# A change to a kernel

A Trainium2 kernel in Tile. Each change is traced through the code before it is run; then its result is given, and at the end why.

## The inputs

From the reference program:

~~~python
D_MODEL = 1024
BATCH = 1
SEQ = 1024
DEPTH = 1
HEAD_DIM = 64
D_ATTN = D_MODEL // 2
D_RWKV = D_MODEL - D_ATTN
D_MIX = D_ATTN + D_RWKV
N_ATTN_HEADS = D_ATTN // HEAD_DIM
N_RWKV_HEADS = D_RWKV // HEAD_DIM
DILATED_BRANCHES = ((128, 1), (512, 4), (2048, 16))
Q_BLOCK = 128
LORA_DECAY = 32
LORA_AAA = 32
LORA_MV = 32
LORA_GATE = 96
D_FF = 4 * D_MODEL
NORM_EPS = 1e-6
GN_EPS = 64e-5
N_SHIFT = 3 * D_RWKV + LORA_DECAY + LORA_AAA + LORA_GATE
N_COLS_FIRST = 3 * D_ATTN + N_SHIFT
N_COLS_REST = N_COLS_FIRST + LORA_MV
kernel_name = "hybrid_dilated_attn_rwkv7_sandwich"
_drawn_inputs = setup_inputs
def setup_inputs(seed: int = 0) -> dict:
    key = jax.random.key(seed)
    ks = iter(jax.random.split(key, 40))
    f32 = jnp.float32
    nrm = lambda shape, scale: jax.random.normal(next(ks), shape, f32) * scale
    gain = lambda shape: 1.0 + nrm(shape, 0.05)
    L1 = DEPTH - 1
    return {
        "x": nrm((BATCH, SEQ, D_MODEL), 1.0),
        "norm_mix_pre": gain((DEPTH, D_MODEL)),
        "norm_mix_post": gain((DEPTH, D_MODEL)),
        "norm_ffn_pre": gain((DEPTH, D_MODEL)),
        "norm_ffn_post": gain((DEPTH, D_MODEL)),
        "w_in_first": nrm((D_MODEL, N_COLS_FIRST), D_MODEL ** -0.5),
        "w_in_rest": nrm((L1, D_MODEL, N_COLS_REST), D_MODEL ** -0.5),
        "mu_shift": jax.random.uniform(next(ks), (DEPTH, N_SHIFT), f32),
        "mu_shift_mv": jax.random.uniform(next(ks), (L1, LORA_MV), f32),
        "attn_out_gain": gain((DEPTH, D_ATTN)),
        "decay_w0": jax.random.uniform(next(ks), (DEPTH, D_RWKV), f32, -5.0, 0.0),
        "decay_up": nrm((DEPTH, LORA_DECAY, D_RWKV), 0.5 * LORA_DECAY ** -0.5),
        "aaa_a0": nrm((DEPTH, D_RWKV), 0.1),
        "aaa_up": nrm((DEPTH, LORA_AAA, D_RWKV), 0.5 * LORA_AAA ** -0.5),
        "mv_v0": nrm((L1, D_RWKV), 0.5),
        "mv_up": nrm((L1, LORA_MV, D_RWKV), 0.5 * LORA_MV ** -0.5),
        "gate_up": nrm((DEPTH, LORA_GATE, D_RWKV), LORA_GATE ** -0.5),
        "k_k": 0.85 + nrm((DEPTH, D_RWKV), 0.1),
        "k_a": 1.0 + nrm((DEPTH, D_RWKV), 0.1),
        "r_k": nrm((DEPTH, N_RWKV_HEADS, HEAD_DIM), 0.1),
        "gn_w": gain((DEPTH, D_RWKV)),
        "gn_b": nrm((DEPTH, D_RWKV), 0.02),
        "w_out": nrm((DEPTH, D_MIX, D_MODEL), D_MIX ** -0.5),
        "w_ffn_up": nrm((DEPTH, D_MODEL, D_FF), D_MODEL ** -0.5),
        "w_ffn_down": nrm((DEPTH, D_FF, D_MODEL), D_FF ** -0.5),
    }
def setup_inputs(seed=0):
    import zlib
    import numpy as np
    out = dict(_drawn_inputs(seed))
    spreads = {}
    factors = {'decay_up': 5.252, 'aaa_a0': 3.836, 'gn_w': 3.302, 'gn_b': 8.0}
    for name, (base, spread) in spreads.items():
        noise = np.random.default_rng([zlib.crc32(name.encode()), seed]).standard_normal(out[name].shape)
        drawn = base * np.exp(spread * noise) if base else spread * noise
        out[name] = __import__('jax').numpy.asarray(drawn.astype(out[name].dtype))
    for name, factor in factors.items():
        out[name] = (out[name] * factor).astype(out[name].dtype)
    return out
~~~

## The kernel

This version passes the check below. Parts that the changes do not touch are left out, as marked.

~~~python
import math
import numpy as np
import concourse.bass as bass
import concourse.tile as tile
from concourse import mybir
F32 = mybir.dt.float32
F32R = mybir.dt.float32r
I32 = mybir.dt.int32
AF = mybir.ActivationFunctionType
OP = mybir.AluOpType
AX = mybir.AxisListType
PSUM = bass.MemoryType.PSUM
DRAM = bass.MemoryType.DRAM
P = 128
S = 1024
D = 1024
KB = D // P
NH = 8
DH = 64
CH = 64
DFF = 4 * D
NORM_EPS = 1e-6
GN_EPS = 64e-5
# ... lines 24 to 30 stand in the diff
PC_W0, PC_A0, PC_KK, PC_KA, PC_RK, PC_N = 34, 38, 42, 46, 50, 54
CC_ID, CC_BONE, CC_MASK, CC_MK32, CC_MN, CC_N = 0, 128, 130, 258, 322, 386
def hybrid_kernel(tc, x, par, cst, strip, win, wup_lora, gup, gnwb, grow, wout, wup, wdown, out, dbg=None):
    nc = tc.nc
    PE, V, A, G = nc.tensor, nc.vector, nc.scalar, nc.gpsimd
    dbg = dbg or {}
    def mm(o, lhsT, rhs, start=True, stop=True):
        return PE.matmul(o, lhsT, rhs, start=start, stop=stop, skip_group_check=True)
    def mm3(o, lh, ll, rh, rl, start, stop):
        mm(o, lh, rh, start, False)
        mm(o, ll, rh, False, False)
        mm(o, lh, rl, False, stop)
    with (
        tc.tile_pool(name="const", bufs=1) as cp,
        tc.tile_pool(name="stage", bufs=2) as stg,
        tc.tile_pool(name="small", bufs=2) as sm,
        tc.tile_pool(name="psum", bufs=2, space=PSUM) as ps,
        tc.tile_pool(name="dram", bufs=1, space=DRAM) as dp,
    ):
        c = cp.tile([P, CC_N], F32, name="cst")
        pr = cp.tile([P, PC_N], F32, name="par")
        ident = c[:, CC_ID:CC_ID + 128]
        bone = c[:, CC_BONE:CC_BONE + 2]
        mask = c[:, CC_MASK:CC_MASK + 128].rearrange("p (a t) -> p a t", a=2)
        def rsqrt(y, xin, n, nm, tg=""):
            p = xin.shape[0]
            ti = sm.tile([P, 16], I32, name=f"rsi_{nm}", tag="rsi" + tg)[:p, :n]
            m = sm.tile([P, 16], F32, name=f"rsm_{nm}", tag="rsm" + tg)[:p, :n]
            V.tensor_scalar(ti, xin.bitcast(I32), 1, None, op0=OP.logical_shift_right)
            V.tensor_scalar(y.bitcast(I32), ti, -1, MAGIC, op0=OP.mult, op1=OP.add)
            for _ in range(3):
                V.tensor_tensor(m, y, y, OP.mult)
                V.scalar_tensor_tensor(m, m, -0.5, xin, OP.mult, OP.mult)
                V.scalar_tensor_tensor(y, m, 1.5, y, OP.add, OP.mult)
        eps = cp.tile([P, 1], F32, name="eps")
        V.memset(eps, NORM_EPS)
        eps1 = cp.tile([P, 1], F32, name="eps1")
        A.activation(eps1, eps, AF.Sqrt)
        def rstd1(y, ssum, nm):
            sq_, v_, m = (sm.tile([P, 1], F32, name=f"r1{c_}_{nm}", tag="r1" + c_, bufs=4) for c_ in "svm")
            A.activation(sq_, ssum, AF.Sqrt, scale=1.0 / D, bias=eps)
            V.tensor_scalar(v_, ssum, -0.5 / D, -0.5 * NORM_EPS, op0=OP.mult, op1=OP.add)
            V.reciprocal(y, sq_)
            V.tensor_tensor(m, y, y, OP.mult)
            V.tensor_tensor(m, m, v_, OP.mult)
            V.scalar_tensor_tensor(y, m, 1.5, y, OP.add, OP.mult)
        r_d = dp.tile([S, 512], F32, name="r_d")
        a_d = dp.tile([S, 512], F32, name="a_d")
        g_d = dp.tile([S, 512], F32, name="g_d")
        x_d = dp.tile([S, D], F32, name="x_d")
        u_d = [dp.tile([P, 16 * 512], F32, name=f"u_d{i}") for i in range(7)]
        t_d = dp.tile([2, 512, S], F32, name="t_d")
# ... lines 83 to 97 left out
        def load_w(src, nm, E=nc.sync):
            raw = stg.tile([P, KB, P], F32, name=f"wr_{nm}", tag="wr", bufs=3)
            E.dma_start(raw, src)
            hi = stg.tile([P, KB, P], F32R, name=f"wh_{nm}", tag="wh")
            lo = stg.tile([P, KB, P], F32R, name=f"wl_{nm}", tag="wl")
            A.activation(hi, raw, AF.Copy)
            return raw, hi, lo
        wslab = lambda i: win[i].rearrange("p (k m) -> p k m", k=KB)
        def proj_mm(nm, hf, hi, lo):
            pz = ps.tile([P, 512], F32, name=f"z_{nm}_{hf}", tag="z")
            ts = slice(hf * 512, hf * 512 + 512)
            for k in range(KB):
                mm3(pz, hi[:, k, :], lo[:, k, :], hT[:, 0, k, ts], hT[:, 1, k, ts], k == 0, k == KB - 1)
            return pz
        def proj(nm, blk, evac):
            raw, hi, lo = load_w(wslab(blk), nm)
            G.tensor_tensor(lo, raw, hi.bitcast(F32), OP.subtract)
            for hf in range(2):
                evac(hf, proj_mm(nm, hf, hi, lo))
# ... lines 117 to 119 left out
        zl = l0.tile([P, S], F32, name="zl")
        z2 = l0.tile([32, S + 1], F32, name="z2")
        with tc.tile_pool(name="xin", bufs=1, side="right") as xp:
# ... lines 123 to 131 left out
            def norm_x(t):
# ... lines 133 to 143 left out
                for q in range(2):
                    tag = ("w", "w") if t % 2 == 0 else ("a", "b")
                    pt = ps.tile([P, 4, P], F32, name=f"xT{t}_{q}", tag=tag[q], bufs=2 if tag[q] == "w" else 1)
                    for b in range(4):
                        kb = 4 * q + b
                        PE.transpose(pt[:, b, :], xt[:, kb * P:(kb + 1) * P], ident)
                    qs = slice(4 * q, 4 * q + 4)
                    A.activation(hT[:, 0, qs, tt], pt, AF.Copy)
                    V.tensor_tensor(hT[:, 1, qs, tt], pt, hT[:, 0, qs, tt].bitcast(F32), OP.subtract)
            def shift_evac(dst, pz, hf, mu, mu_1, carry, o=0):
                A.activation(dst[:, o:o + 512], pz, AF.Copy, scale=mu_1)
# ... lines 155 to 162 left out
            for hf in range(2):
                pg = ps.tile([P, 512], F32, name=f"gp{hf}", tag="z")
                mm(pg, one, gpre[0:1, hf * 512:hf * 512 + 512])
# ... lines 166 to 182 left out
            def low1(hf):
                shift_evac(zl, proj_mm("L1", hf, hi1, lo1), hf, pr[:, PC_MUL:PC_MUL + 1], mu1[:, 12:13], cl, hf * 512)
            def low2(hf):
                pz = ps.tile([P, 512], F32, name=f"z_L2_{hf}", tag="z")
                ts = slice(hf * 512, hf * 512 + 512)
                for k in range(KB):
                    for q in range(2):
                        mm(pz, hi2[:, k, :], hT[:, q, k, ts], k == 0 and q == 0, k == KB - 1 and q == 1)
                zt = xp.tile([32, 512], F32, name=f"zt{hf}", tag="zt")
                A.activation(zt, pz[32:64, :], AF.Copy)
# ... lines 193 to 200 left out
            shift_evac(zl, pz, 0, pr[:, PC_MUL:PC_MUL + 1], mu1[:, 12:13], cl)
# ... lines 202 to 227 left out
            A.activation(th, zl[0:32], AF.Tanh)
            V.tensor_copy(xa0, zl[32:64])
            for dst, src in ((TW, th), (TA, xa0)):
                for r in (0, 64):
                    A.activation(dst[r:r + 32], src, AF.Copy)
# ... lines 233 to 255 left out
        def lora():
# ... lines 257 to 261 left out
            A.activation(sg[0:32], sg[0:32], AF.Tanh, scale=0.5)
            A.activation(sg[64:128], zl[64:128], AF.Tanh, scale=0.5)
            V.tensor_scalar(sg[0:32], sg[0:32], 0.5, 0.5, op0=OP.mult, op1=OP.add)
            V.tensor_scalar(sg[64:128], sg[64:128], 0.5, 0.5, op0=OP.mult, op1=OP.add)
            A.activation(sgh, sg, AF.Copy)
# ... lines 267 to 269 left out
            for b in range(4):
                for q, T_ in ((0, TW), (1, TA)):
                    tl2 = lp.tile([P, S], F32, name=f"tl{b}_{q}", tag="tl2", bufs=2)
                    for hf in range(2):
                        pw = ps.tile([P, 512], F32, name=f"pw_{b}_{q}_{hf}", tag="w")
                        mm(pw, LU[:, q, b * P:(b + 1) * P], T_[:, hf * 512:hf * 512 + 512])
                        A.activation(tl2[:, hf * 512:hf * 512 + 512], pw, AF.Tanh, scale=0.5, bias=w0h[:, 4 * q + b:4 * q + b + 1])
# ... lines 277 to 281 left out
                    out_.append((t_d[q, b * P:(b + 1) * P, :], tl2))
                    if len(out_) > 1:
                        nc.sync.dma_start(*out_.pop(0))
                    yield 0.5, 1.5
            yield 0.0, 3.0
            nc.sync.dma_start(*out_.pop(0))
        def gate():
            for t in range(8):
# ... lines 290 to 293 left out
                A.activation(go, pg, AF.Copy)
                nc.scalar.dma_start(g_d[t * P:(t + 1) * P, :], go)
                yield 0.7, 0.7
# ... lines 297 to 302 left out
        R = {}
        own = (slice(0, 64), slice(64, 128))
        lo, hi = own
# ... lines 306 to 308 left out
        def t5(name, tag, bufs=1):
            return R["p"].tile([P, 512], F32, name=name, tag=tag, bufs=bufs)
        def bank(name, tag, shape=(P, 8, 64), bufs=1):
            return ps.tile(list(shape), F32, name=name, tag=tag, bufs=bufs)
        def norms(p):
            pst = bank(f"pst{p}", "a", (P, 512))
            for f in range(2):
                k_ = KR[4 + p, f]
                sq = t5(f"sq{p}_{f}", "Rt", 2)
                A.activation(sq, k_, AF.Square, scale=pr[:, PC_KK + p:PC_KK + p + 1])
                for t in range(4):
                    mm(pst[:, 8 * f + 2 * t:8 * f + 2 * t + 2], sq[:, t * P:(t + 1) * P], bone)
# ... lines 321 to 324 left out
            yield 2.0, 4.0
        def load_pair(p):
            IN[p] = [R["p"].tile([P, 4, 512], F32, name=f"in{p}_{f}", tag="T1", bufs=2) for f in range(2)]
# ... lines 328 to 330 left out
            yield 0.0, 0.0
        def pre_pair(p):
            col = lambda base: pr[:, base + p:base + p + 1]
            PcL, BON, n2, T = R["PcL"], R["BON"], N2.pop(p), IN.pop(p)
            for f in range(2):
                T[f] = [KR[4 + p, f], T[f][:, 0], T[f][:, 1], KR[p, f]]
            pn = [bank(f"pn{p}_{f}", "bc"[f], (P, 512)) for f in range(2)]
            for f in range(2):
                nb = t5(f"nb{p}_{f}", ("bv", "ysq")[f])
                V.tensor_copy(c8(nb), bc(n2[:, 8 * f:8 * f + 8], 64))
                for t in range(4):
                    PE.transpose(pn[f][:, t * P:(t + 1) * P], nb[:, t * P:(t + 1) * P], ident)
            yield 0.8, 5.0
            N = Ns[p] = R["p"].tile([P, 16, 64], F32, name=f"N{p}", tag="N", bufs=2)
            AB, Pts = [], []
            for f in range(2):
                k_, cum, tha, r_ = T[f]
                Pt = R["p"].tile([P, 8, 65], F32, name=f"P{p}_{f}", tag=("P", "gw0")[f])
                Pts.append(Pt)
                G.memset(Pt[:, :, 0:1], 1.0)
                A.activation(Pt[:, :, 1:65], c8(cum), AF.Exp, scale=-DECAY)
                A.activation(cum, cum, AF.Exp, scale=DECAY)
            for f in range(2):
# ... lines 354 to 357 left out
                ar = R["p"].tile([P, 8, 2, 64], F32, name=f"ar{p}_{f}", tag="HV", bufs=2)
                bk = R["p"].tile([P, 8, 2, 64], F32, name=f"bk{p}_{f}", tag=("AR", "K3")[f])
                AB.append((ar, bk))
# ... lines 361 to 363 left out
                pN = bank(f"pN{p}_{f}", "w", bufs=2)
                for cc in range(8):
                    for h in range(2):
                        mm(pN[own[h], cc], bk[own[h], cc, 0, :], ar[own[h], cc, 0, :])
                V.tensor_tensor(N[:, 8 * f:8 * f + 8], pN, maskn.unsqueeze(1).to_broadcast([P, 8, 64]), OP.mult)
                yield 1.0, (3.0, 2.5)[f]
            for h in range(2):
                nc.sync.dma_start(d_full(n_d[p % 2], h), N[own[h]])
            for f in range(2):
                k_, cum, tha, r_ = T[f]
                ar, bk = AB[f]
                for h in range(2):
                    gcopy(PcL[:, 8 * f:8 * f + 8, p, h], Pts[f][own[h], :, 64])
                G.tensor_tensor(ar[:, :, 1, :], c8(r_), Pts[f][:, :, 1:65], OP.mult)
                km = t5(f"km{p}_{f}", ("bv", "ysq")[f])
                A.activation(km, tha, AF.Identity, scale=ka2[:, p:p + 1], bias=ka2[:, 4 + p:5 + p])
# ... lines 380 to 382 left out
            yield 0.0, 4.0, f"N{p}"
            pb = bank(f"pb{p}", "a", (P, 512))
            for f in range(2):
                for t in range(4):
                    mm(pb[:, 8 * f + 2 * t:8 * f + 2 * t + 2], T[f][3][:, t * P:(t + 1) * P], bone)
            V.tensor_copy(BON[:, :, p, :], pb[:, 0:16].rearrange("p (t h) -> p t h", h=2))
            yield 1.8, 1.0, f"B{p}"
            for f, (ar, bk) in enumerate(AB):
                for d, src in ((ar_d, ar), (bk_d, bk)):
                    for c_ in range(2):
                        nc.sync.dma_start(d[4 * f:4 * f + 4, :, c_, p, :].rearrange("t n m -> n t m"),
                                          src[:, c_::2].rearrange("p t s m -> p t (s m)"))
            yield 0.0, 0.0
        def subst(p):
            nd, zd = n_d[p % 2], z_d[p % 2]
            Gp = R["p"].tile([P, 272], F32, name=f"G{p}", tag="G")
            Zp = R["p"].tile([P, 272], F32, name=f"Zt{p}", tag="Zt")
            Gt, Zt = (t[:, 0:256].rearrange("p (i j) -> p i j", j=16) for t in (Gp, Zp))
            Gb, Zb = (t.rearrange("p (b x) -> p b x", b=2)[:, :, 0:128].rearrange("p b (i j) -> p b i j", j=16) for t in (Gp, Zp))
            nc.sync.dma_start(Gt, d_blk(nd))
            G.memset(Zp, 0.0)
            G.memset(Zp[:, 0:256:17], 1.0)
            V.tensor_copy(Zp[:, 1:255:17], Gp[:, 1:255:17])
            tmp = R["p"].tile([P, 512], F32, name=f"tmp{p}", tag="HX")
# ... lines 407 to 420 left out
            yield 0.0, 16.0
            nc.sync.dma_start(d_blk(zd), Zt)
            yield 0.0, 3.0
        def merge(p):
            N, zd = Ns.pop(p), z_d[p % 2]
            t16 = lambda nm, tag, bufs=1: R["p"].tile([P, 16, 64], F32, name=f"{nm}{p}", tag=tag, bufs=bufs)
            Z, X, W = t16("Z", "Z"), t16("X", "VU"), t16("W", "Zq", 2)
            for h in range(2):
                nc.sync.dma_start(Z[own[h]], d_full(zd, h))
            V.transpose(fl(X), fl(Z))
            yield 0.0, 4.0
            for f in range(2):
                fs = slice(8 * f, 8 * f + 8)
                pu = bank(f"qu1_{p}_{f}", "bc"[f])
                for cc in range(8):
                    for h in (0, 64):
                        mm(pu[h:h + 64, cc], N[h:h + 64, 8 * f + cc], X[h:h + 64, 8 * f + cc])
                A.activation(W[:, fs], pu, AF.Copy)
            yield 2.4, 1.5
            for f in range(2):
                fs = slice(8 * f, 8 * f + 8)
                pu = bank(f"qu2_{p}_{f}", "bc"[f])
                for cc in range(8):
                    for h in (0, 64):
                        mm(pu[h:h + 64, cc], W[h:h + 64, 8 * f + cc], Z[h:h + 64, 8 * f + cc])
                V.copy_predicated(Z[:, fs], mk32.unsqueeze(1).to_broadcast([P, 8, 64]), pu)
            V.transpose(fl(X), fl(Z))
            yield 2.4, 4.0
            pu = bank(f"qu3_{p}", "b", (P, 16, 32))
            for cc in range(16):
                for h in (0, 64):
                    mm(pu[h + 32:h + 64, cc], N[h:h + 32, cc, 32:64], X[h:h + 32, cc, 0:32])
            for h in (0, 64):
                A.activation(W[h + 32:h + 64, :, 0:32], pu[h + 32:h + 64], AF.Copy)
            yield 1.4, 1.8
            pu = bank(f"qu4_{p}", "c", (P, 16, 32))
            for cc in range(16):
                for h in (0, 64):
                    mm(pu[h + 32:h + 64, cc], Z[h + 32:h + 64, cc, 32:64], W[h + 32:h + 64, cc, 0:32])
            for h in (0, 64):
                A.activation(X[h + 32:h + 64, :, 0:32], pu[h + 32:h + 64], AF.Copy)
            yield 1.1, 2.0
            for h in range(2):
                for c_ in range(2):
                    nc.sync.dma_start(zp_d[:, :, c_, p, h, :].rearrange("n r m -> r n m"), X[own[h], c_::2])
            yield 0.0, 0.0
        def unit_ld(n):
            ar = R["p"].tile([P, 2, 4, 2, 64], F32, name=f"AR{n}", tag="AR")
            k3 = R["p"].tile([P, 2, 4, 2, 64], F32, name=f"K3{n}", tag="K3")
            fm = lambda t: t.rearrange("p c q s m -> p (c q s m)")
            nc.sync.dma_start(fm(ar), ar_d[n].rearrange("n c q m -> n (c q m)"))
            nc.sync.dma_start(fm(k3), bk_d[n].rearrange("n c q m -> n (c q m)"))
            IN[n] = (ar, k3)
            yield 0.0, 3.5
        def unit_zl(n):
            ZP[n] = R["p"].tile([64, 16, 64], F32, name=f"Zp{n}", tag="Zq", bufs=2)
            nc.sync.dma_start(fl(ZP[n]), zp_d[n].rearrange("r c q h m -> r (c q h m)"))
            yield 0.0, 3.5
        def unit_ab(n, st):
            sm2 = lambda t: t.rearrange("p s m -> p (s m)")
# ... lines 481 to 486 stand in the diff
                    for h in range(2):
# ... lines 488 to 493 stand in the diff
                        for h in range(2):
# ... lines 495 to 520 stand in the diff
                R["gwb"] = [R["p"].tile([P, 512], F32, name=f"gw{q}", tag=f"gw{q}") for q in range(2)]
                for q in range(2):
                    nc.sync.dma_start(R["gwb"][q], gnwb[q:q + 1, :].to_broadcast([P, 512]))
                HVs[0] = new_HV(0)
                G.memset(HVs[0][lo, 0], 0.0)
            if n < 7:
                HVs[n + 1] = new_HV(n + 1)
            HV = HVs.pop(n)
            VU = R["p"].tile([P, 2, 8, 64], F32, name=f"VU{n}", tag="VU")
            Y = t5(f"Y{n}", "Y", 2)
            ts = slice(n * P, (n + 1) * P)
            for c_ in range(2):
                nc.sync.dma_start(fl(VU[hi, c_]), vc_d[n * P + 64 * c_:n * P + 64 * c_ + 64, :])
# ... lines 534 to 548 stand in the diff
                    V.tensor_tensor(HX, O[lo], HX, OP.add)
                    V.tensor_tensor(dst, HX, bc(R["PcL"][:, 2 * n + c_].rearrange("p q h -> p (q h)"), 64), OP.mult)
                A.activation(c8(Y)[own[c_]], O[hi], AF.Copy)
                if c_ == 0:
                    yield 1.1, 1.5
                    bv, gg = t5(f"bv{n}", "bv"), t5(f"gg{n}", "gg")
                    nc.sync.dma_start(bv, v_d[ts, :])
                    nc.sync.dma_start(gg, g_d[ts, :])
            ysq = t5(f"ysq{n}", "ysq")
            A.activation(ysq, Y, AF.Square)
            vr = sm.tile([P, 8], F32, name=f"vr{n}", tag="vr")
            rs = sm.tile([P, 8], F32, name=f"rs{n}", tag="rs")
            V.tensor_reduce(vr, c8(ysq), axis=AX.X, op=OP.add)
            V.tensor_scalar(vr, vr, 1.0 / DH, GN_EPS, op0=OP.mult, op1=OP.add)
            rsqrt(rs, vr, 8, f"gn{n}", "g")
            V.tensor_tensor(c8(bv), c8(bv), bc(R["BON"][:, n].rearrange("p q h -> p (q h)"), 64), OP.mult)
            G.tensor_tensor(bv, bv, R["gwb"][1], OP.add)
            V.tensor_tensor(c8(Y), c8(Y), bc(rs, 64), OP.mult)
            G.tensor_tensor(Y, Y, R["gwb"][0], OP.mult)
            V.tensor_tensor(Y, Y, bv, OP.add)
            G.tensor_tensor(Y, Y, gg, OP.mult)
            yield 1.1, 10.0, f"C{n}"
            nc.sync.dma_start(r_d[ts, :], Y)
            yield 0.0, 0.0
        def new_HV(n):
            HV = R["p"].tile([P, 2, 8, 64], F32, name=f"HV{n}", tag="HV", bufs=2)
            for c_ in range(2):
                tt = slice(n * P + 64 * c_, n * P + 64 * c_ + 64)
                nc.sync.dma_start(fl(HV[hi, c_]), vc_d[tt, :])
            return HV
        def v_out(p, hf):
            zt_ = VZ.pop((p, hf))
            pv = bank(f"pv{p}_{hf}", "y")
            for t in range(4):
                PE.transpose(fl(pv[:, 2 * t:2 * t + 2]), zt_[:, t * P:(t + 1) * P], ident)
            mv = sm.tile([P, 8], F32, name=f"mv{p}_{hf}", tag="mv")
            V.tensor_reduce(mv, pv, axis=AX.X, op=OP.add)
            V.tensor_scalar(mv, mv, 1.0 / DH, None, op0=OP.mult)
            vt = evp.tile([P, 512], F32, name=f"vt{p}_{hf}", tag="ev", bufs=3)
            vc = evp.tile([P, 512], F32, name=f"vc{p}_{hf}", tag="ev", bufs=3)
            A.activation(c8(vt), pv, AF.Copy)
            V.tensor_tensor(c8(vc), pv, bc(mv, 64), OP.subtract)
            yield 0.5, 3.0
            for d, src in ((v_d, vt), (vc_d, vc)):
                nc.sync.dma_start(d[hf * 512:hf * 512 + 512, p * P:(p + 1) * P].rearrange("(t q) m -> q t m", q=P),
                                  src.rearrange("p (t m) -> p t m", t=4))
            yield 0.0, 2.5
        def proj_spill(nm, i, shift):
            last = [None]
            def ev(hf, pz):
                zt_ = evp.tile([P, 512], F32, name=f"ev_{nm}_{hf}", tag="ev" if i >= 8 else "kr", bufs=3 if i >= 8 else 8)
# ... lines 600 to 602 left out
                    shift_evac(zt_, pz, hf, pr[:, PC_MU + i:PC_MU + i + 1], mu1[:, i:i + 1], last[0])
                elif shift:
                    zb = evp.tile([P, 513], F32, name=f"eb_{nm}_{hf}", tag="eb")
                    if hf == 0:
                        G.memset(zb[:, 0:1], 0.0)
                    else:
                        gcopy(zb[:, 0:1], last[0][:, 512:513])
                    last[0] = zb
                    A.activation(zb[:, 1:513], pz, AF.Copy, scale=pr[:, PC_MU + i:PC_MU + i + 1])
                    A.activation(zt_, pz, AF.Copy, scale=mu1[:, i:i + 1])
                    G.tensor_tensor(zt_, zt_, zb[:, 0:512], OP.add)
                else:
                    A.activation(zt_, pz, AF.Copy)
                if i < 8:
                    KR[i, hf] = zt_
                elif i < 12:
                    VZ[i - 8, hf] = zt_
                else:
                    A.dma_start(zs_d[i, :, hf * 512:hf * 512 + 512], zt_)
            return ev
        def slabs(todo, done):
            def pick():
                j = next((j for j, t in enumerate(todo) if t[3] is None or t[3] in done), None)
                if j is None:
                    return None
                u = todo.pop(j)
                raw, hi_, lo_ = load_w(wslab(2 + u[1]), u[0], A)
                G.tensor_tensor(lo_, raw, hi_.bitcast(F32), OP.subtract)
                return u, hi_, lo_
            nxt = None
            while todo or nxt:
                nxt = nxt or pick()
                if not nxt:
                    yield None
                    continue
                (nm, i, shift, _), hi_, lo_ = nxt
                nxt = pick()
                ev = proj_spill(nm, i, shift)
                for hf in range(2):
                    pz = ps.tile([P, 512], F32, name=f"z_{nm}_{hf}", tag="z")
                    ts = slice(hf * 512, hf * 512 + 512)
                    for k in range(KB):
                        mm3(pz, hi_[:, k, :], lo_[:, k, :], hT[:, 0, k, ts], hT[:, 1, k, ts], k == 0, k == KB - 1)
                        if k == KB - 1:
                            ev(hf, pz)
                        yield 0.7, [f"{nm}_{hf}", nm][:1 + hf] if k == KB - 1 else []
        def drive(todo, jobs):
            now, done, live = 0.0, {}, []
            z = slabs(todo, done)
            jobs = list(jobs)
            while jobs or live:
# ... lines 654 to 663 stand in the diff
                            got = next(e[2], None)
                        if got is None:
                            done[e[1][0]] = now
                            live.remove(e)
                        else:
# ... lines 669 to 681 stand in the diff
                            done[nm] = now
            return z
        def open_units():
            lp_ctx.__exit__(None, None, None)
            l0_ctx.__exit__(None, None, None)
            R["ctx"] = tc.tile_pool(name="rwkv", bufs=1, side="right")
            R["p"] = R["ctx"].__enter__()
            R["PcL"] = R["p"].tile([64, 16, 4, 2], F32, name="PcL")
            R["BON"] = R["p"].tile([P, 8, 4, 2], F32, name="BON")
            yield 0.0, 0.0
        def open_tr():
            R["TR"] = [trp.tile([P, 2, 4, 2, 2, 64], F32, name=f"TR{i}", tag=f"TR{i}") for i in range(2)]
            for i in range(2):
                G.memset(R["TR"][i][hi].rearrange("p c q h s m -> p (c q h) s m")[:, :, 1, :], 0.0)
            yield 0.0, 0.0
        todo = [(f"{n}{p}", 4 * j + p, True, need if p > 1 else None) for p in range(4)
                for j, n, need in ((1, "k", f"N{p - 2}"), (0, "r", f"pre{p - 2}"))]
        todo += [(f"v{p}", 8 + p, True, None) for p in range(4)]
        todo += [(f"{n}{p}", 12 + 4 * j + p, False, "C7" if p == 3 else None) for p in range(4) for j, n in ((0, "aq"), (1, "ak"), (2, "av"))]
        st, HVs, Ns, N2, VZ, KR, IN, ZP = {}, {}, {}, {}, {}, {}, {}, {}
        jobs = [("lora", lora, [], 8.0, 0), ("open", open_units, ["lora"], 0.0, 0)]
        for p in range(4):
            jobs.append((f"norm{p}", lambda p=p: norms(p), ["open", f"k{p}"], 3.0, PRI[0]))
            jobs.append((f"ld{p}", lambda p=p: load_pair(p), [f"B{p - 1}"] if p else ["open"], 0.0, PRI[0]))
            jobs.append((f"pre{p}", lambda p=p: pre_pair(p), [f"norm{p}", f"r{p}", f"ld{p}"] + ([f"pre{p - 1}"] if p else []) + ([f"mrg{p - 2}"] if p > 1 else []), 0.0, PRI[0]))
        for p in range(4):
            jobs.append((f"sub{p}", lambda p=p: subst(p), [f"N{p}"] + ([f"sub{p - 1}"] if p else []) + ([f"mrg{p - 2}"] if p > 1 else []), 0.0, PRI[1]))
            jobs.append((f"mrg{p}", lambda p=p: merge(p), [f"sub{p}"] + ([f"mrg{p - 1}"] if p else []), 0.0, PRI[1]))
        for p in range(4):
            for hf in range(2):
                jobs.append((f"vo{p}_{hf}", lambda p=p, hf=hf: v_out(p, hf), [f"v{p}_{hf}"], 4.0, PRI[0]))
        jobs.append(("gate", gate, ["open"], 4.0, 0))
        jobs.append(("tr", open_tr, ["gate"], 0.0, 0))
        for n in range(8):
# ... lines 716 to 723 stand in the diff
        R["ctx"].__exit__(None, None, None)
        tr_ctx.__exit__(None, None, None)
        ev_ctx.__exit__(None, None, None)
        ev_ctx = tc.tile_pool(name="ev2", bufs=2)
        evp = ev_ctx.__enter__()
        w2_ctx = tc.tile_pool(name="w2", bufs=4, side="right")
        w2p = w2_ctx.__enter__()
        at_ctx = tc.tile_pool(name="attn", bufs=2, side="right")
        ap_ = at_ctx.__enter__()
        sq4 = cp.tile([P, 4, 8], F32, name="sq4")
        sa = cp.tile([P, 2, 8], F32, name="sa")
        stripT = ap_.tile([P, S], F32, name="stripT", bufs=1)
        nc.sync.dma_start(stripT, strip)
        last_av = [None]
        def attn_pair(p):
            QS, KH, KL = [], [], []
            for h in range(2):
                qr = ap_.tile([P, S], F32, name=f"qr{p}_{h}", tag="raw")
                for d in range(2):
                    nc.sync.dma_start(qr[own[d]], zs_d[12 + p, h * 64:h * 64 + 64, :])
                qs = ap_.tile([P, S], F32R, name=f"qs{p}_{h}", tag="qs")
                G.tensor_scalar(qs, qr, -0.125, 0.0, op0=OP.mult, op1=OP.add)
                V.scalar_tensor_tensor(qs[64:128], qr[64:128], -0.125, qs[64:128].bitcast(F32), OP.mult, OP.subtract)
                QS.append(qs)
            for h in range(2):
                kr = ap_.tile([P, S], F32, name=f"kr{p}_{h}", tag="raw")
                for d in range(2):
                    nc.sync.dma_start(kr[own[d]], zs_d[16 + p, h * 64:h * 64 + 64, :])
                kh = ap_.tile([P, S], F32R, name=f"kh{p}_{h}", tag="kh")
                kl = ap_.tile([P, S], F32R, name=f"kl{p}_{h}", tag="kl")
                gcopy(kh, kr)
                V.tensor_tensor(kl, kr, kh.bitcast(F32), OP.subtract)
                KH.append(kh)
                KL.append(kl)
            vT = ap_.tile([P, S], F32, name=f"vT{p}", tag="raw")
            nc.sync.dma_start(vT, zs_d[20 + p])
            Vt = ap_.tile([P, 8, P], F32, name=f"Vt{p}", tag="Vt", bufs=1)
            for q in range(2):
                pt = ps.tile([P, 4, P], F32, name=f"vt{p}_{q}", tag="yb"[q], bufs=1)
                for t in range(4):
                    PE.transpose(pt[:, t], vT[:, (4 * q + t) * P:(4 * q + t + 1) * P], ident)
                A.activation(Vt[:, 4 * q:4 * q + 4, :], pt, AF.Copy)
            den = sm.tile([P, 8, 2], F32, name=f"den{p}", tag="den")
            rden = sm.tile([P, 8, 2], F32, name=f"rden{p}", tag="rden")
            pend = []
            def av(po, i, ii, PTs):
                for h in range(2):
                    for j in range(i + 1):
                        last_av[0] = mm(po[:, ii, h], PTs[h][:, j], Vt[:, j, h * 64:h * 64 + 64], j == 0, j == i)
            for qg in range(2):
                po = ps.tile([P, 4, 2, 64], F32, name=f"po{p}_{qg}", tag="by"[qg], bufs=1)
                for ii in range(4):
# ... lines 776 to 778 left out
                    for h in range(2):
# ... lines 780 to 782 left out
                        for k in range(nbk):
                            lo, hi = 512 * k, min(w, 512 * k + 512)
                            pS = ps.tile([P, 512], F32, name=f"pS{p}_{i}_{h}_{k}", tag="w")
                            for q in range(2):
                                mm(pS[:, :hi - lo], QS[h][:, i * P:(i + 1) * P], (KH, KL)[q][h][:, lo:hi], q == 0, q == 1)
                            so = S - w + lo
                            V.tensor_tensor_reduce(Sx[:, lo:hi], pS[:, :hi - lo], stripT[:, so:so + hi - lo], 1.0,
                                                   3e38 if k == 0 else mn[:, 0:1], OP.add, OP.min,
                                                   accum_out=mn[:, k:k + 1])
                        A.activation(Sx[:, :w], Sx[:, :w], AF.Exp, scale=-1.0, bias=mn[:, nbk - 1:nbk],
                                     accum_out=den[:, i, h:h + 1])
                        PT = ap_.tile([P, 8, P], F32, name=f"PT{p}_{i}_{h}", tag="PT", bufs=4)
                        for k in range(nbk):
                            nb_ = min(4, i + 1 - 4 * k)
                            pt = ps.tile([P, 4, P], F32, name=f"pT{p}_{i}_{h}_{k}", tag="ac"[k], bufs=1)
                            for j in range(nb_):
                                PE.transpose(pt[:, j], Sx[:, (4 * k + j) * P:(4 * k + j + 1) * P], ident)
                            if k == 0:
                                A.activation(PT[:, 0:nb_], pt[:, 0:nb_], AF.Copy)
                            else:
                                V.tensor_copy(PT[:, 4:4 + nb_], pt[:, 0:nb_])
                        PTs.append(PT)
                    pend.append((i, ii, PTs))
# ... lines 806 to 818 left out
        def load_wo(k, pool, tag):
            raw = stg.tile([P, D], F32, name=f"wo{k}", tag="wr", bufs=3)
            nc.sync.dma_start(raw, wout[k * P:(k + 1) * P, :])
            w = WO[k] = pool.tile([P, 2, D], F32R, name=f"WO{k}", tag=tag, bufs=4)
            if k < 4:
                ga = pr[:, PC_GATT + k:PC_GATT + k + 1]
                A.activation(w[:, 0], raw, AF.Copy, scale=ga)
                V.scalar_tensor_tensor(w[:, 1], raw, ga, w[:, 0].bitcast(F32), OP.mult, OP.subtract)
            else:
                A.activation(w[:, 0], raw, AF.Copy)
                G.tensor_tensor(w[:, 1], raw, w[:, 0].bitcast(F32), OP.subtract)
        for p in range(3):
            with tc.high_priority(offset=PRI[3]):
# ... lines 832 to 840 left out
        if "R" in dbg:
            nc.sync.dma_start(dbg["R"], r_d)
# ... lines 843 to 854 left out
        def half_t(t, m, g, tag):
            pt = ps.tile([P, 4, P], F32, name=f"mxt{g}{t}", tag=tag, bufs=2 if tag in "zw" else 1)
            for j in range(4):
                PE.transpose(pt[:, j], m[:, j * P:(j + 1) * P], ident)
            mx = stg.tile([P, 2, 4, P], F32R, name=f"mx{g}{t}", tag="wh" if g == "r" else "wl")
            A.activation(mx[:, 0], pt, AF.Copy)
# ... lines 861 to 866 left out
        def half_a(t, tag):
            m = mp.tile([P, 512], F32, name=f"ma{t}", tag="ma")
            nc.sync.dma_start(m, a_d[t * P:(t + 1) * P, :])
            A.activation(m, m, AF.Copy, scale=sa[:, 1, t:t + 1])
# ... lines 871 to 877 left out
        def mix_x1(t, pm, y=None):
            tt = slice(t * P, (t + 1) * P)
            xt = stg.tile([P, D], F32, name=f"xr{t}", tag="wr", bufs=3)
            nc.sync.dma_start(xt, x[tt, :])
            st = sm.tile([P, 8], F32, name=f"st{t}", tag="st", bufs=4)
# ... lines 883 to 890 left out
            for n in range(2):
                A.activation(jm, src[n], AF.Square, accum_out=st[:, 2 + n:3 + n])
            V.tensor_tensor(st[:, 2:3], st[:, 2:3], st[:, 3:4], OP.add)
            rstd1(st[:, 4:5], st[:, 2:3], f"m{t}")
            for n in range(2):
                ns = slice(n * 512, n * 512 + 512)
                V.scalar_tensor_tensor(y[:, ns], src[n], st[:, 4:5], gpM[:, ns], OP.mult, OP.mult)
# ... lines 898 to 900 left out
            A.activation(jh, y, AF.Square, accum_out=st[:, 5:6])
            rstd1(st[:, 6:7], st[:, 5:6], f"h{t}")
            yg = mp.tile([P, D], F32, name=f"yg{t}", tag="yg")
            V.tensor_tensor(yg, y, gF, OP.mult)
            A.activation(yg, yg, AF.Copy, scale=st[:, 6:7])
            return yg
        def mix_h2(t, yg, between=None):
# ... lines 908 to 911 left out
            for q in range(2):
                pt.append(ps.tile([P, 4, P], F32, name=f"h2t{t}_{q}", tag="cy"[q], bufs=1))
                for j in range(4):
                    PE.transpose(pt[q][:, j], yg[:, (4 * q + j) * P:(4 * q + j + 1) * P], ident)
            for q in range(h, 2):
                A.activation(HB[q, h][:, 0, :, qs], pt[q], AF.Copy)
# ... lines 918 to 922 left out
            V.tensor_tensor(f(T1), pt[0], B11[:, 0, :, qs], OP.subtract)
            V.tensor_tensor(f(T1), f(T1), B11[:, 1, :, qs], OP.subtract)
            V.tensor_tensor(f(T2), pt[1], f(T1), OP.subtract)
# ... lines 926 to 928 left out
            V.tensor_tensor(f(T3), f(T2), B11[:, 0, :, qs], OP.subtract)
            V.tensor_tensor(f(T3), f(T3), B11[:, 1, :, qs], OP.subtract)
            V.tensor_tensor(f(T4), B21[:, 0, :, qs], f(T2), OP.subtract)
# ... lines 932 to 934 left out
        with tc.high_priority(offset=PRI[3]):
            attn_pair(3)
        rx, part, pms = {0: half_r(ORD[0], "z"), 1: half_r(ORD[1], "z")}, {}, {}
        for i in range(2):
# ... lines 939 to 941 left out
            for n in range(2):
                A.activation(part[i][:, n * 512:n * 512 + 512], pr_[n], AF.Copy)
# ... lines 944 to 957 left out
        T2, T1, T3, T4 = (h2p.tile([P, 4, 512], F32, name=f"T{k}", tag="T", bufs=5) for k in (2, 1, 3, 4))
# ... lines 959 to 962 left out
        pe_order = tc.manual_schedule(engines={mybir.EngineType.PE})
        pe_order.__enter__()
        for i in range(8):
# ... lines 966 to 970 left out
            ygs[i] = mix_x1(ORD[i], pms.pop(i), part.get(i))
# ... lines 972 to 979 left out
        XT, YT, ZT = "zzww", "ab", "cy"
        op2 = lambda w, o: tuple((w[q] if isinstance(w, list) else w[:, q])[:, o * 512:o * 512 + 512].rearrange("p (k m) -> p k m", k=4) for q in range(2))
        def bank(nm, tag):
            return ps.tile([P, 512], F32, name=nm, tag=tag, bufs=2 if tag in "zw" else 1)
        def split_w(raw, nm, E=V, pool=None):
            w = (pool or w2p).tile([P, 2, D], F32R, name=f"wo{nm}", tag="w2" if pool is None else "wx", bufs=4 if pool is None else 3)
            n = raw.shape[1]
            A.activation(w[:, 0, 0:n], raw, AF.Copy)
            E.tensor_tensor(w[:, 1, 0:n], raw, w[:, 0, 0:n].bitcast(F32), OP.subtract)
            return w
        def up_raw(cb, nm):
            raw = stg.tile([P, D], F32, name=f"wr_up{nm}", tag="wr", bufs=3)
# ... lines 992 to 994 left out
            s21 = stg.tile([P, D], F32, name=f"s21_{j}", tag="wh")
# ... lines 996 to 1010 left out
        def up_first(j, w):
            XB[j] = bank(f"X{j}", XT[j % 4])
            prod(XB[j], op2(w, 0), HQ[0, 0], True)
            y = bank(f"Y{j}", "w" if j == 2 else YT[j % 2])
# ... lines 1015 to 1022 left out
        TS = {k: [t] for k, t in ((2, T2), (1, T1), (3, T3), (4, T4))}
        early_, late = slice(0, 384), slice(384, 512)
        for k, v in TS.items():
            v.append(tp.tile([P, 4, 512], F32R, name=f"T{k}h", tag="woA", bufs=4))
            A.activation(v[1][:, :, early_], v[0][:, :, early_], AF.Copy)
        def t_low(k, qs, E):
            raw, hi, lo = TS[k]
            E.tensor_tensor(lo[:, :, qs], raw[:, :, qs], hi.bitcast(F32)[:, :, qs], OP.subtract)
        new_low = lambda k: TS[k].append(h2p.tile([P, 4, 512], F32R, name=f"T{k}l", tag="T", bufs=5))
# ... lines 1032 to 1035 left out
        raw = up_raw(4, "e2")
        W1[2] = [stg.tile([P, D], F32R, name=f"w12{q}", tag=("wh", "wl")[q]) for q in range(2)]
        A.activation(W1[2][0], raw, AF.Copy)
        V.tensor_tensor(W1[2][1], raw, W1[2][0].bitcast(F32), OP.subtract)
        def t2_late():
            A.activation(TS[2][1][:, :, late], T2[:, :, late], AF.Copy)
# ... lines 1042 to 1044 left out
        for k in (1, 3, 4):
            A.activation(TS[k][1][:, :, late], TS[k][0][:, :, late], AF.Copy)
# ... lines 1047 to 1052 left out
        with tc.tile_pool(name="ffn", bufs=1) as fp:
# ... lines 1054 to 1062 left out
            def keep(nm, src):
                s = fp.tile([P, 512], F32, name=nm, tag="cp", bufs=3)
                A.activation(s, src, AF.Copy)
# ... lines 1066 to 1071 left out
            def up_last(j, ws, c11):
# ... lines 1073 to 1075 left out
                Z = bank(f"Z{j}", ZT[j % 2])
# ... lines 1077 to 1086 left out
                S = [fp.tile([P, 512], F32, name=f"S{k}_{j}", tag="uq", bufs=8) for k in (1, 2, 3, 4)]
# ... lines 1088 to 1116 left out
        with tc.tile_pool(name="ffd", bufs=1) as fp:
            gpF = fp.tile([P, D], F32, name="gpF")
            E1, E2, E3 = ([fp.tile([P, 512], F32, name=f"E{k}_{q}") for q in range(4)] for k in (1, 2, 3))
            st = fp.tile([P, 8, 4], F32, name="stF")
# ... lines 1121 to 1155 left out
                ur = stg.tile([P, D], F32, name=f"ur{i}_{g}", tag="wr", bufs=3)
# ... lines 1157 to 1168 left out
            def square(src, t, n):
                jk = fp.tile([P, 512], mybir.dt.bfloat16, name=f"jf{t}_{n}", tag="jf", bufs=1)
                A.activation(jk, src, AF.Square, accum_out=st[:, t, n:n + 1])
# ... lines 1172 to 1175 left out
            def final(t, c, xt):
                V.tensor_tensor(st[:, t, 2:3], st[:, t, 0:1], st[:, t, 1:2], OP.add)
                rstd1(st[:, t, 3:4], st[:, t, 2:3], f"f{t}")
                for n in range(2):
                    ns = slice(n * 512, n * 512 + 512)
                    V.scalar_tensor_tensor(xt[:, ns], c[n], st[:, t, 3:4], xt[:, ns], OP.mult, OP.add)
                    nc.sync.dma_start(out[t * P:(t + 1) * P, ns], xt[:, ns])
            gn = (gpF[:, 0:512], gpF[:, 512:1024])
            XB_ = [bank(f"dX{q}", "zzab"[q]) for q in range(4)]
            YB_ = [bank(f"dY{q}", "wwcy"[q]) for q in range(4)]
            for s, (i, bx) in enumerate(((0, "X"), (1, "Y"), (2, "X"), (3, "Z"), (4, "X"), (5, "Z"), (6, "X"))):
                if i == 1:
                    nc.sync.dma_start(gpF, grow[3:4, :].to_broadcast([P, D]))
                if i == 3:
                    YB_ = [bank(f"dZ{q}", "wwcy"[q]) for q in range(4)]
# ... lines 1191 to 1202 left out
                for q in range(4):
                    if i == 0:
                        A.activation(E1[q], pb[q], AF.Copy)
                    elif i == 2:
                        A.activation(E2[q], pb[q], AF.Copy)
                    elif i == 3:
                        A.activation(E3[q], pb[q], AF.Copy)
# ... lines 1210 to 1223 left out
def host_layout(inp):
# ... lines 1225 to 1245 left out
    s_, t_ = np.meshgrid(np.arange(64), np.arange(64), indexing="ij")
    m2 = [np.stack([(s_ < t_) * f, (s_ <= t_) * 1.0], 1) for f in (-0.5, 1.0)]
# ... lines 1248 to 1252 left out
    cst[:, CC_MN:CC_MN + 64] = np.tile((s_ < t_) * -0.5, (2, 1))
# ... lines 1254 to 1270 left out
def kernel(**inputs):
# ... lines 1272 to 1276 left out
    for name in _INS:
        a = np.ascontiguousarray(t[name])
        arrays[f"in_{name}_dram"] = a
        args.append(nc.dram_tensor(f"in_{name}_dram", a.shape, mybir.dt.from_np(a.dtype), kind="ExternalInput").ap())
    args.append(nc.dram_tensor("out_0_dram", (S, D), F32, kind="ExternalOutput").ap())
# ... lines 1282 to 1285 left out
~~~

## The check

Each version is built for the chip and then run in the instruction-level simulator with its race detector on. The run must end, and the outputs must be finite and agree with the reference within bounds. A version can fail by a data race, a semaphore race, a deadlock, NaN or inf, wrong values, a read of memory that it has not written, or a refusal by the build. The simulator fills memory that was never written with NaN and refuses most reads of bytes that still belong to an earlier tile. Tile gives a tile its slot at its first write; tiles of one tag take their slots in the order in which the code first writes them, while other ready work may be reordered; a deadlock over slots is found when the kernel is built.

## Change 1, to the kernel above

~~~diff
--- before.py
+++ after.py
@@ -24,7 +24,7 @@
 MAGIC = 0x5F3759DF
 DECAY = 0.5 * math.exp(-0.5)
 NEG = 1e30
-WAIT = {'mrg1.0': 26.0, 'mrg1.3': 4.0, 'norm3': 3.0, 'mrg2.0': 15.5, 'ab0': 15.5, 'ab1': 5.5, 'mrg3.0': 40.5, 'vo3_1': 8.0, 'c0.3': 2.0, 'c0.1': 3.5, 'c1.2': 5.0, 'e2': 5.0, 'c1.3': 4.0, 'c2.1': 5.0, 'c3.1': 4.5, 'e2.0': 3.0, 'c3': 2.5, 'e4': 1.0, 'c4.1': 1.5, 'c4.2': 3.0, 'e6': 1.0, 'e7': 1.0, 'c5.2': 6.0, 'e6.0': 3.0, 'pre1.0': 10.0, 'vo2_0': 3.5, 'e0': 8.0, 'c1': 2.5, 'mrg0.0': 29.5, 'vo2_1': 5.0, 'c1.1': 3.0, 'vo0_1': 5.0, 'e3': 0.5, 'c2.3': 0.5, 'c3.2': 4.0}
+WAIT = {'mrg1.0': 26.0, 'mrg1.3': 4.0, 'mrg2.0': 15.5, 'mrg3.0': 20.0, 'vo3_1': 8.0, 'pre1.0': 10.0, 'e0': 8.0, 'mrg0.0': 29.5}
 XG = (0, 1, 0, 1, 1, 0, 1, 0)
 PRI = (300, 600, 3500, 2500)
 PC_GPRE, PC_GFFN, PC_GATT, PC_MU, PC_MUL = 0, 8, 16, 20, 32
@@ -481,6 +481,7 @@
             ar, k3 = IN.pop(n)
             T1 = R["p"].tile([P, 2, 4, 2, 2, 64], F32, name=f"T1_{n}", tag="T1", bufs=2)
             T2 = R["TR"][n % 2]
+            st[n] = (T1, T2)
             for c_ in range(2):
                 pp = [bank(f"p{h}_{n}_{c_}", "w", (P, 4, 2, 64), 2) for h in range(2)]
                 for q in range(4):
@@ -488,6 +489,8 @@
                         mm(pp[h][:, q], sm2(k3[own[h], c_, q]), sm2(ar[own[h], c_, q]))
                 for h in range(2):
                     V.tensor_tensor(T1[:, c_, :, h], pp[h], mask.unsqueeze(1).to_broadcast([P, 4, 2, 64]), OP.mult)
+                A.activation(T2[lo, c_].rearrange("p q h s m -> p (q h) s m")[:, :, 1, :],
+                             T1[lo, c_].rearrange("p q h s m -> p (q h) s m")[:, :, 1, :], AF.Copy)
                 if c_ == 0:
                     pt = [bank(f"ptk{h}_{n}", "ab"[h]) for h in range(2)]
                     for cq in range(8):
@@ -495,26 +498,22 @@
                             PE.transpose(pt[h][:, cq], sm2(k3[own[h], cq // 4, cq % 4]), ident[own[h], own[h]])
                     for h in range(2):
                         A.activation(T2[:, :, :, h, 0, :].rearrange("p c q m -> p (c q) m"), pt[h], AF.Copy)
-                    yield 1.7, 2.5
-            flat = lambda t: t.rearrange("p c q h s m -> p (c q h) s m")
-            A.activation(flat(T2[lo])[:, :, 1, :], flat(T1[lo])[:, :, 1, :], AF.Copy)
+                    yield 1.7, 2.5, f"h{n}"
             yield 1.0, 2.5, f"P{n}"
             for h in range(2):
                 nc.sync.dma_start(T1[lo, :, :, h].rearrange("p c q s m -> p (c q) (s m)"),
                                   ar_d[n, own[h]].rearrange("n c q m -> n (c q) m"))
-            st[n] = (T1, T2)
             yield 0.0, 0.0
         def unit_e(n, st):
-            T2 = st[n][1]
+            T2 = R["TR"][n % 2]
             Zp = ZP.pop(n)
             for c_ in range(2):
-                for g in range(2):
-                    E = bank(f"E{n}_{c_}_{g}", "ab"[g], (P, 4, 128))
-                    t2 = T2[lo, c_, 2 * g:2 * g + 2].rearrange("p q h s m -> p (q h) (s m)")
-                    for i in range(4):
-                        mm(E[lo, i], Zp[:, 8 * c_ + 4 * g + i], t2[:, i])
-                    A.activation(t2, E[lo], AF.Copy, scale=-0.5)
-                yield 1.0, 2.0
+                E = bank(f"E{n}_{c_}", "ab"[c_], (P, 4, 128))
+                for i in range(8):
+                    mm(E[own[i % 2], i // 2], Zp[:, 8 * c_ + i], T2[lo, c_, i // 2, i % 2].rearrange("p s m -> p (s m)"))
+                for h in range(2):
+                    A.activation(T2[lo, c_, :, h].rearrange("p q s m -> p q (s m)"), E[own[h]], AF.Copy, scale=-0.5)
+                yield 0.9, 2.0, f"E{n}_{c_}", (f"P{n}",)
         def unit_c(n, st, HVs):
             T1, T2 = st.pop(n)
             if n == 0:
@@ -534,15 +533,15 @@
             yield 0.0, 0.0
             for c_ in range(2):
                 O = bank(f"O{n}_{c_}", "cy"[c_])
-                for s_ in range(2):
-                    for i in range(8):
+                for i in range(8):
+                    for s_ in range(2):
                         mm(O[own[s_], i], T1[:, c_, i // 2, i % 2, s_, :], HV[:, c_, i], i == 0, False)
                 A.activation(VU[lo, c_], O[lo], AF.Copy)
                 HX = R["p"].tile([64, 8, 64], F32, name=f"HX{n}_{c_}", tag="HX")
                 G.tensor_tensor(HX, HV[lo, c_], VU[lo, c_], OP.subtract)
-                yield 1.1, 1.0
-                for s_ in range(2):
-                    for i in range(8):
+                yield 1.1, 1.0, None, (f"E{n}_{c_}",)
+                for i in range(8):
+                    for s_ in range(2):
                         mm(O[own[s_], i], T2[:, c_, i // 2, i % 2, s_, :], VU[:, c_, i], False, True)
                 if n < 7 or c_ == 0:
                     dst = HV[lo, 1] if c_ == 0 else HVs[n + 1][lo, 0]
@@ -654,10 +653,10 @@
                 for j in list(jobs):
                     if all(x in done for x in j[2]):
                         jobs.remove(j)
-                        live.append([max([done[x] for x in j[2]] + [0.0]) + WAIT.get(j[0], j[3]), j, None, 0])
+                        live.append([max([done[x] for x in j[2]] + [0.0]) + WAIT.get(j[0], j[3]), j, None, 0, ()])
                 live.sort(key=lambda e: order[e[1][0]])
                 for e in live:
-                    if e[0] <= now:
+                    if e[0] <= now and all(x in done for x in e[4]):
                         if e[2] is None:
                             e[2] = e[1][1]()
                         with tc.high_priority(offset=e[1][4]):
@@ -669,13 +668,14 @@
                             now += got[0]
                             e[0] = now + WAIT.get(f"{e[1][0]}.{e[3]}", got[1])
                             e[3] += 1
-                            if len(got) > 2:
+                            if len(got) > 2 and got[2]:
                                 done[got[2]] = now
+                            e[4] = got[3] if len(got) > 3 else ()
                         break
                 else:
                     step = next(z, None)
                     if step is None:
-                        now = min(e[0] for e in live)
+                        now = min(e[0] for e in live if all(x in done for x in e[4]))
                     else:
                         now += step[0]
                         for nm in step[1]:
@@ -716,8 +716,8 @@
             jobs.append((f"ld{n + 4}", lambda n=n: unit_ld(n), [f"P{n - 1}"] if n else ["pre3", "tr"], 0.0 if n else 3.0, PRI[1]))
             jobs.append((f"zl{n}", lambda n=n: unit_zl(n), [f"e{n - 2}"] if n > 1 else ["mrg3"], 0.0 if n > 1 else 3.0, PRI[1]))
             jobs.append((f"ab{n}", lambda n=n: unit_ab(n, st), [f"ld{n + 4}"] + ([f"C{n - 2}"] if n > 1 else []), 0.0, PRI[1]))
-            jobs.append((f"e{n}", lambda n=n: unit_e(n, st), [f"ab{n}", f"zl{n}"] + ([f"e{n - 1}"] if n else []), 0.0, PRI[1]))
-            jobs.append((f"c{n}", lambda n=n: unit_c(n, st, HVs), [f"e{n}"] + [f"vo{p}_{hf}" for p in range(4) for hf in range(2)] + ([f"C{n - 1}"] if n else []), 4.0 if n == 0 else 1.5, PRI[2]))
+            jobs.append((f"e{n}", lambda n=n: unit_e(n, st), [f"h{n}", f"zl{n}"] + ([f"e{n - 1}"] if n else []), 1.0, PRI[1]))
+            jobs.append((f"c{n}", lambda n=n: unit_c(n, st, HVs), [f"ab{n}"] + [f"vo{p}_{hf}" for p in range(4) for hf in range(2)] + ([f"C{n - 1}"] if n else []), 4.0 if n == 0 else 1.5, PRI[2]))
         order = {j[0]: i for i, j in enumerate(jobs)}
         with tc.manual_schedule(engines={mybir.EngineType.PE, mybir.EngineType.SP}):
             rest = drive(todo, jobs)
~~~

### Trace

1. Hunks in order.
- `WAIT`: entries removed (`ab0`, `ab1`, `norm3`, `vo0_1`, `vo2_0`, `vo2_1`, all `c*`, most `e*`), `mrg3.0` 40.5 to 20.0.
- `unit_ab`: `st[n]` is stored early, the s=1 copy T1→T2 (partitions 0-63) is split per `c_`, and the mid yield gains the name `h{n}`.
- `unit_e`: takes `R["TR"][n % 2]`; one E bank per `c_` (tag a, then b) replaces two; outputs go to both partition halves; the yield names `E{n}_{c_}` and demands `P{n}`.
- `unit_c`: the `i` and `s_` loops swap; the yield before the T2 matmuls demands `E{n}_{c_}`.
- `drive`: live entries gain a fifth field, a gate.
- Jobs: `e{n}` needs `h{n}` instead of `ab{n}`; `c{n}` needs `ab{n}` instead of `e{n}`.

2. Does the split copy feed `unit_e` in time? At c_=0, `unit_ab` writes `T2[lo,0]` s=1. The ptk copies then write s=0 for both c, and `h{n}` follows. `E{n}_0` reads `T2[lo,0,...]` with both s, all written. `unit_e` then stops on `(f"P{n}",)`. `P{n}` is reported after trip c_=1, which writes `T2[lo,1]` s=1. Every read is traced after its write.

3. Are the E indices right? Old: `Zp[:, 8c+4g+i]` with `q = 2g + i//2`, h = i%2. New: `Zp[:, 8c+i]`, q = i//2, h = i%2. For i=5 this gives q=2, h=1, and the old g=1, i=1 gives the same index. The output `E[own[1], 2]` is evacuated to `T2[lo,c,2,1]`. Same product.

4. Is the E bank legal? (P,4,128) fp32 is 2048 bytes, one bank. The halves 0-63 and 64-127 are different quadrants, and both matmuls take K rows 0-63, so they are one row tile and different column tiles. The Trainium skill's PSUM page says that `first_mm` clears a bank × the written quadrants; each output is a single matmul, so nothing that accumulates is cleared. The move from partitions 64-127 to 0-63 has the form of `A.activation(c8(Y)[own[c_]], O[hi], AF.Copy)`, which stands in the code for c_=0.

5. Does the swapped loop in `unit_c` break accumulation? `O[own[s_], i]` gets start at `i == 0` for each s_, so each half's two quadrants are cleared once, by that half's first matmul. Later i overwrite cleared columns and the T2 pass adds. The order within each half is unchanged.

6. The gates in `drive`: `min(e[0] for e in live if ...)` needs an ungated entry. `e{n}` waits on `P{n}`, which `ab{n}` reports ungated. `c{n}` waits on `E{n}_c`, which `e{n}` reports. The names do not collide (`E0_0` against `e0`). The job graph has no cycle. That only covers Python; slots come next.

7. What went with the removed edge c→e? Formerly `c0` needed `e0`, which needs `zl0`, which needs `mrg3`. Now `c0` needs `ab0` and the vo jobs. `ab0` needs `ld4`, which needs `pre3` and `tr`. Nothing there holds `mrg3`. Could `c0` be traced inside `mrg3`, and do they share slots?
- `merge`: `t16("X", "VU")`, bufs 1; banks `"bc"` for qu1, qu2, then b for qu3 and c for qu4.
- `unit_c`: `VU{n}` tag `"VU"`, bufs 1; `O{n}_0` tag c, bufs 1, held over the gated yield.
They share both, so the times decide.

8. The `drive` clock by hand, 11.2 per slab, job costs added to `now`:
- lora from 8 to about 27, then open; gate and tr about 42.
- k0 about 12, r0 about 26, k1 about 47, r1 about 63.
- norm0 30 to 36; pre0 36, N0 about 50, pre0 ends about 57.
- sub0 50 + 16 + 3 = 69. mrg0 69 + 29.5 = 98.5, then about 17 of yields: 116.
- pre1 63 + 10.8, N1 about 82. sub1 about 101. mrg1 116 + 26, done about 161.
- N2 about 130, sub2 about 149. mrg2 161 + 15.5 + 17, about 194.
- pre3 needs mrg1: from 161, N3 about 174.5, pre3 ends about 181.5.
- sub3 174.5 + 19, about 194. mrg3 starts about 194, resumes at 214 by `'mrg3.0': 20.0`, ends about 231.

9. On the other side, ld4: 181.5 + 3.0 + 3.5, about 188. `ab0` now has no 15.5 delay: 188, then 1.7 + 2.5, 1.0 + 2.5, done about 196. The v slabs: about six slabs from 90 plus job costs put v3 near 180. vo3_1: 180 + 8 + 0.5 + 3 + 2.5, about 195. So `c0` becomes eligible at about 196 + 4 = 200, while `mrg3` sleeps until 214. `drive` sorts by `order`, but takes the first entry with `e[0] <= now`; `mrg3` is not ready, so `c0` is traced. The gap to the end of `mrg3` is about 30 units. Left-out lines of `subst` could only add yields that push `mrg3` later.

10. Follow that trace order.
- At about 194: `V.transpose(fl(X), fl(Z))` gives X3 the VU slot.
- At about 200: `nc.sync.dma_start(fl(VU[hi, c_]), vc_d[...])` is the first write of VU0, on SP, and needs X3 released.
- X3's last reader is `nc.sync.dma_start(zp_d[...], X[own[h], c_::2])`, traced near 231, also on SP.
`tc.manual_schedule(engines={PE, SP})` keeps SP in traced order. VU0's load waits for X3's release, and the release waits for a store queued behind that load. This is a cycle.

11. PSUM gives a second one. `O0_0` takes bank c near 200 and stops on `E0_0`. `E0_0` needs `zl0`, hence the whole of `mrg3`. Its qu1_3 and qu2_3 (f=1) and qu4_3 need bank c and stand on PE ahead of the matmuls that finish `O0_0`. Bank c is freed only by reads after those matmuls. Another cycle.

12. If the estimate were off and `c0` came before X3's first write, VU0 would hold the slot until its T2 matmuls, which need `E0_0` and so `mrg3`, whose X3 wants that slot. It is still a cycle. Only a `c0` later than the end of `mrg3` escapes; that needs an error of some 30 units.

13. Remaining place: T1 and TR for n+2 still wait on `C{n}` through `ab{n}`'s list. AR and K3 reload after `P{n-1}`, when all their readers are traced. Both close.

14. Weighing: the data paths of the E rework hold. The lost order between `mrg3` and `c0` crosses the single slots VU and bank c under fixed PE and SP order. The forecast is a slot deadlock found while building. The doubt lies in hand-estimated clock values.

Verdict before the run: it deadlocks (chance of passing: 14 in 100).

### Result

The version deadlocked.

~~~text
DeadlockException: Deadlock detected!
Tile VU0_2970 (needed by I-2972, InstDMACopy from kernel.py::532) is waiting for a slot of tag 'VU' of pool 'rwkv' (bufs=1); all of that tag's slots are held by X3_2873.
Tile wh_ak1_3209 (needed by I-3211, InstActivation from kernel.py::103) is waiting for a slot of tag 'wh' of pool 'stage' (bufs=2); all of that tag's slots are held by wh_aq1_3039, wh_av0_2860.
Tile wr_ak2_4339 (needed by I-4340, InstDMACopy from kernel.py::100) is waiting for a slot of tag 'wr' of pool 'stage' (bufs=3); all of that tag's slots are held by wr_ak1_3207, wr_aq2_3439, wr_av1_3312.
Tile qu1_3_1_3083 (needed by I-3084, InstMatmult from kernel.py::38) is waiting for a slot of tag 'c' of pool 'psum' (bufs=1); all of that tag's slots are held by O0_0_2974.
If the tiles on a line above must be live at the same time, raise bufs= for their tag or give some of them another tag.
  line 1282, in kernel: with tile.TileContext(nc) as tc:
~~~

## Trying a fix

Steps 10 and 11 found it: `VU0_2970` waits for `X3_2873` in `VU`, and `qu1_3_1_3083` waits for `O0_0_2974` in bank `c`. The `wh` and `wr` lines likely follow from the stalled PE order. The `c{n}` dependency list must again put `c0` behind `mrg3`.

~~~diff
--- before.py
+++ after.py
@@ -718,5 +718,5 @@
             jobs.append((f"ab{n}", lambda n=n: unit_ab(n, st), [f"ld{n + 4}"] + ([f"C{n - 2}"] if n > 1 else []), 0.0, PRI[1]))
             jobs.append((f"e{n}", lambda n=n: unit_e(n, st), [f"h{n}", f"zl{n}"] + ([f"e{n - 1}"] if n else []), 1.0, PRI[1]))
-            jobs.append((f"c{n}", lambda n=n: unit_c(n, st, HVs), [f"ab{n}"] + [f"vo{p}_{hf}" for p in range(4) for hf in range(2)] + ([f"C{n - 1}"] if n else []), 4.0 if n == 0 else 1.5, PRI[2]))
+            jobs.append((f"c{n}", lambda n=n: unit_c(n, st, HVs), [f"ab{n}"] + [f"vo{p}_{hf}" for p in range(4) for hf in range(2)] + ([f"C{n - 1}"] if n else ["mrg3"]), 4.0 if n == 0 else 1.5, PRI[2]))
         order = {j[0]: i for i, j in enumerate(jobs)}
         with tc.manual_schedule(engines={mybir.EngineType.PE, mybir.EngineType.SP}):
~~~

With `mrg3` complete, the last reads of `X3` and of the bank `c` tiles are traced before `VU0` and `O0_0`. Later units follow through `C{n - 1}`. While `O0_0` waits for `E0_0`, `unit_e` needs only bank `a` and no merge remains. `mrg3` does not depend on `c0`, so no job cycle arises. The remaining risk is a second fault in the gates or the cross-half copies, or a slot conflict in left-out lines. Chance of passing: 88 in 100.

The patched version passed the check.

The run confirms that ordering `c0` behind `mrg3` removes the deadlock, and that no second fault stops the check; the patched version was not run on a chip. The patch cures the fault for the check. It gives up tracing `c0` during `mrg3`, while `c0` may still start before `e0`. Naming `"zl0"` in the same list would also order it, since `zl0` needs `mrg3`; no run tested that.

## Why change 1 failed

A tile needs its single slot released by the last use of the tile before it. Neither that use nor any work that it waits for may stand on PE or SP behind work that waits for the slot. The rule comes from the code's `bufs=1`, its `tc.manual_schedule` and the message. Before the change, `e0` in the list of `c0` carried `mrg3` through `zl0`, and so protected both shared tags.

On a chip. The build stops while the instructions are being ordered, so no program exists and nothing reaches a chip.

The trace in hindsight. The forecast was right, by the real cause. Step 7 decided it with the lost `mrg3` edge and the two shared tags; steps 10 and 11 followed both cycles, and they hold. Neither cycle is left in the patched version, where `c0` follows `mrg3`.

The result settles the doubt of step 14 about the clock of steps 8 and 9: `c0` was written between X3 and `qu1_3_1`, as estimated, so step 12's alternative order did not occur. The clock was partly a guess: the v-slab time, and `subst`, whose middle is left out ("could only add yields"). Recounted from printed yields, the rest of `mrg0` after its long wait takes 16.6, and 188 for the load of `ab0` gives 195.7 for its end.

To carry over. When a job's dependency is narrowed so that it starts earlier, list the earlier jobs that the old edge ordered transitively, and check each for single-slot tags shared with the job, above all where PE and SP keep traced order.
